# A change to a kernel

A Trainium2 kernel in Tile for eight cores. Each change is traced through the code before it is run; then its result is given, and at the end why.

## The inputs

From the reference program:

~~~python
D_MODEL = 1024
BATCH = 1
SEQ = 256
DEPTH = 1
MEM_LEN = 256
MOBA_HEADS = 8
MOBA_HEAD_DIM = 64
MOBA_BLOCK = 256
MOBA_TOPK = 3
MOBA_Q_CHUNK = 32
RET_HEADS = 4
RET_QK_DIM = 128
RET_V_DIM = 128
RET_CHUNK = 128
ROPE_BASE = 10000.0
MEM_HEADS = 4
MEM_HEAD_DIM = 128
REL_BUCKETS = 32
REL_MAX_DIST = 2048
D_FF = 2816
CONV_WIDTH = 3
EPS = 1e-6
NEG_INF = -1e30
MOBA_W = MOBA_HEADS * MOBA_HEAD_DIM
RET_QK_W = RET_HEADS * RET_QK_DIM
RET_V_W = RET_HEADS * RET_V_DIM
MEM_W = MEM_HEADS * MEM_HEAD_DIM
IN_SIZES = (MOBA_W, MOBA_W, MOBA_W, RET_QK_W, RET_QK_W, RET_V_W, RET_V_W, MEM_W, D_MODEL, D_MODEL, D_MODEL)
IN_SPLIT_AT = tuple(int(s) for s in np.cumsum(IN_SIZES)[:-1])
D_IN = int(sum(IN_SIZES))
kernel_name = "hybrid_moba_retention_memory_block"
_drawn_inputs = setup_float32
def setup_float32(seed: int = 0) -> dict:
    key = jax.random.key(0)
    ks = jax.random.split(key, 18)
    f32 = jnp.float32
    L = DEPTH
    def dense(k, shape, fan_in):
        return jax.random.normal(k, shape, f32) * fan_in ** -0.5
    def gain(k, shape):
        return 1.0 + 0.02 * jax.random.normal(k, shape, f32)
    return {
        "x": jax.random.normal(ks[0], (BATCH, SEQ, D_MODEL), f32),
        "mem": jax.random.normal(ks[1], (BATCH, MEM_LEN, D_MODEL), f32),
        "g_mix": gain(ks[2], (L, D_MODEL)),
        "w_in": dense(ks[3], (L, D_MODEL, D_IN), D_MODEL),
        "rel_bias": 0.5 * jax.random.normal(ks[4], (REL_BUCKETS, MOBA_HEADS), f32),
        "ret_gn_gain": gain(ks[5], (L, RET_V_W)),
        "g_mem": gain(ks[6], (L, D_MODEL)),
        "w_mem_kv": dense(ks[7], (L, D_MODEL, 2 * MEM_W), D_MODEL),
        "w_br_attn": dense(ks[8], (L, MOBA_W, D_MODEL), MOBA_W),
        "w_br_ret": dense(ks[9], (L, RET_V_W, D_MODEL), RET_V_W),
        "w_br_mem": dense(ks[10], (L, MEM_W, D_MODEL), MEM_W),
        "w_out": dense(ks[11], (L, D_MODEL, D_MODEL), D_MODEL),
        "g_ffn": gain(ks[12], (L, D_MODEL)),
        "w_up": dense(ks[13], (L, D_MODEL, 2 * D_FF), D_MODEL),
        "conv_w": dense(ks[14], (L, CONV_WIDTH, 2 * D_FF), CONV_WIDTH),
        "conv_b": 0.02 * jax.random.normal(ks[15], (L, 2 * D_FF), f32),
        "w_down": dense(ks[16], (L, D_FF, D_MODEL), D_FF),
        "g_final": gain(ks[17], (D_MODEL,)),
    }
def setup_float32(seed=0):
    import zlib
    import numpy as np
    out = dict(_drawn_inputs(seed))
    spreads = {}
    factors = {'g_mix': 3.677,
     'ret_gn_gain': 7.899,
     'g_mem': 8.0,
     'g_ffn': 13.132,
     'conv_b': 12.597,
     'g_final': 8.229,
     'rel_bias': 2.822}
    for name, (base, spread) in spreads.items():
        noise = np.random.default_rng([zlib.crc32(name.encode()), seed]).standard_normal(out[name].shape)
        drawn = base * np.exp(spread * noise) if base else spread * noise
        out[name] = jnp.asarray(drawn.astype(out[name].dtype))
    for name, factor in factors.items():
        out[name] = (out[name] * factor).astype(out[name].dtype)
    return out
def setup_inputs():
    return {k: jnp.asarray(v).astype(jnp.bfloat16) for k, v in setup_float32(0).items()}
~~~

## The kernel

This version passes the check below. Lines that stand in the diff are not repeated here, as marked.

~~~python
import math
import numpy as np
import ml_dtypes
import concourse.bass as bass
from concourse import mybir
BF = mybir.dt.bfloat16
F32 = mybir.dt.float32
AF = mybir.ActivationFunctionType
OP = mybir.AluOpType
AX = mybir.AxisListType
EPS = 1e-6
GROUP = [list(range(8))]
def input_shard_spec():
    r8 = ("core_a", "core_b", "hbm")
    return {
        "rel_bias": (None, r8),
        "w_br_attn": (None, None, r8),
        "w_br_ret": (None, None, r8),
        "w_br_mem": (None, None, r8),
        "w_out": (None, None, r8),
        "g_ffn": (None, r8),
        "w_down": (None, None, r8),
        "g_final": (r8,),
    }
def _bf(a):
    return np.ascontiguousarray(np.asarray(a, np.float32).astype(ml_dtypes.bfloat16))
def _constants():
    ident = np.eye(128, dtype=np.float32)
    half = 64
    inv = 10000.0 ** (-np.arange(half, dtype=np.float32) / half)
    ang = np.arange(256, dtype=np.float32)[:, None] * inv[None, :]
# ... lines 32 to 38 stand in the diff
    dec = np.zeros((4, 128, 384), np.float32)
    for h in range(4):
        d0 = np.where(i >= j, np.exp(lg[h] * np.maximum(i - j, 0)), 0.0)
        d1 = np.where(i[:, :128] >= j, np.exp(lg[h] * np.maximum(i[:, :128] - j, 0)), 0.0)
        dec[h] = np.concatenate([d0, d1], 1) * (128 ** -0.5)
    onehot = np.zeros((33, 512), np.float32)
    for jj in range(511):
        d = jj - 255
        if d < 0:
            onehot[32, jj] = -1e30
            continue
        if d < 16:
            b = d
        else:
            b = 16 + int(np.float32(np.log(np.float32(d) / np.float32(16))) / np.float32(math.log(128.0)) * np.float32(16))
            b = min(b, 31)
        onehot[b, jj] = 1.0
    onehot[32, 511] = -1e30
    return _bf(ident), _bf(rot), _bf(dec), _bf(onehot)
def kernel(tc, ins, outs):
    nc = tc.nc
    out = outs[0]
    ident_np, rot_np, dec_np, onehot_np = _constants()
    ident_d = nc.inline_tensor(ident_np, "c_ident")
    rot_d = nc.inline_tensor(rot_np, "c_rot")
    dec_d = nc.inline_tensor(dec_np, "c_dec")
    onehot_d = nc.inline_tensor(onehot_np, "c_onehot")
    pid = nc.partition_id()
    is_ret = pid < 4
    role = pid // 4
    head = pid % 4
    w_in = ins["w_in"][0]
    w_kv = ins["w_mem_kv"][0]
    from contextlib import ExitStack
    with ExitStack() as st:
        cp = st.enter_context(tc.sbuf_pool(name="cp", bufs=1))
        wk = st.enter_context(tc.sbuf_pool(name="wk", bufs=2))
        dr = st.enter_context(tc.tile_pool(name="dr", bufs=1, space=bass.MemoryType.DRAM))
        pst = st.enter_context(tc.psum_pool(name="pst", bufs=2))
        psm = st.enter_context(tc.psum_pool(name="psm", bufs=6))
        def T(shape, dt, name, pool=cp):
            return pool.tile(shape, dt, name=name)
        def PT(name):
# ... lines 82 to 145 stand in the diff
                out=wu[:, :, s, :],
                in_=ins["w_up"][0][:, bass.ds(pid * 352 + 2816 * s, 352)].rearrange("(k p) c -> p k c", p=128),
# ... lines 148 to 166 stand in the diff
        nc.vector.tensor_scalar(gf32[:], gf[:], 0.5, None, OP.mult)
        ident2 = T([128, 128], BF, "ident2")
        nc.vector.tensor_scalar(ident2[:], ident[:], 2.0, None, OP.mult)
        onesb = T([128, 1], BF, "onesb")
        nc.vector.memset(onesb[:], 1.0)
        epsc = T([128, 1], F32, "epsc")
        nc.vector.memset(epsc[:], EPS)
        ones8 = T([8, 128], F32, "ones8")
        nc.vector.memset(ones8[:], 1.0)
        ya_all = T([64, 8, 256], BF, "ya_all")
        yr_all = T([128, 8, 256], BF, "yr_all")
        mg_all = T([128, 8, 256], BF, "mg_all")
        h_all = T([128, 8, 256], BF, "h_all")
        ss_all = T([8, 256], F32, "ss_all")
        a_all = [T([128, 8, 256], BF, f"a_all{i}") for i in range(2)] + [T([96, 8, 256], BF, "a_all2")]
        f_all = T([128, 8, 264], BF, "f_all")
        cc = st.enter_context(
            tc.collective(
                replica_groups=GROUP,
                shared_outs=[t[:] for t in (ya_all, yr_all, mg_all, h_all, ss_all, *a_all, f_all)],
                sems=9,
            )
        )
        sems = list(cc.sems)
        def bcast(dst, src, pat):
            s = sems.pop(0)
            inc = cc.remote_dma_broadcast_einops(dst, src, remote_sem=s, repeat=pat)
            cc.wait_inc(s, inc, acquire=[dst])
        bps = PM("bps")
        relb = T([33, 128], BF, "relb")
        nc.vector.tensor_copy(relb[:], relx[:, 0:1].to_broadcast([33, 128]))
        nc.tensor.matmul(bps[:], lhsT=relb[:], rhs=oneh[:], start=True, stop=True)
# ... lines 199 to 235 stand in the diff
                    k = q * 2 + k2
# ... lines 237 to 243 stand in the diff
                    k = q * 2 + k2
                    if k2 == 0:
# ... lines 246 to 253 stand in the diff
        def proj_N(ps, w, xt, m):
            for k in range(8):
                nc.tensor.matmul(ps, lhsT=xt[:, k, m * 128 : m * 128 + 128], rhs=w(k), start=(k == 0), stop=(k == 7))
        qk = PM("qk")
# ... lines 258 to 277 stand in the diff
        for m in range(2):
            s = PM("s")
            n = 128 * (m + 1)
            nc.tensor.matmul(s[:, 0:n], lhsT=qT[:, m * 128 : m * 128 + 128], rhs=kT[:, 0:n], start=True, stop=False)
# ... lines 282 to 288 stand in the diff
        pT = T([128, 384], BF, "pT")
        nc.vector.tensor_copy(pT[:], tpa[:, 0:384])
        yps = PM("yps")
        nc.tensor.matmul(yps[0:64, 0:256], lhsT=va[:, 0, :], rhs=pT[:, 0:256], start=True, stop=False)
        nc.tensor.matmul(yps[0:64, 128:256], lhsT=va[:, 1, :], rhs=pT[:, 256:384], start=False, stop=True)
        yaT = T([64, 256], BF, "yaT")
        nc.vector.tensor_copy(yaT[:], yps[0:64, 0:256])
        bcast(ya_all[:], yaT[:], "R p f -> S p R f")
# ... lines 297 to 324 stand in the diff
            sd = T([128, 384], BF, "sd")
            nc.vector.tensor_tensor(sd[:], sp[:, 0:384], dec[:], OP.mult)
            yp = PM("ryp")
# ... lines 328 to 364 stand in the diff
                    nc.tensor.transpose(tpm[:, kt * 256 + m * 128 : kt * 256 + m * 128 + 128], pm[:, m, kt * 128 : kt * 128 + 128], ident[:])
            pmT = T([128, 512], BF, "pmT")
            nc.vector.tensor_copy(pmT[:], tpm[:, 0:512])
            yp = PM("myp")
            for kt in range(2):
                nc.tensor.matmul(yp[:, 0:256], lhsT=vr[:, kt, :], rhs=pmT[:, kt * 256 : kt * 256 + 256], start=(kt == 0), stop=(kt == 1))
            nc.vector.tensor_copy(yT[:], yp[:, 0:256])
        bcast(yr_all[:], yT[:], "R p f -> S p R f")
        tz = T([128, 3, 256], BF, "tz")
# ... lines 374 to 380 stand in the diff
        m0 = T([128, 256], F32, "m0")
        nc.vector.scalar_tensor_tensor(m0[:], tz[:, 0, :], 1.0, pa[:, 0:256], OP.add, OP.mult)
        prm = PM("prm")
        for b in range(2):
            for r in range(4):
                nc.tensor.matmul(prm[:, b * 256 : b * 256 + 256], lhsT=wbr[:, b * 4 + r, :], rhs=yr_all[:, b * 4 + r, :], start=(r == 0), stop=(r == 3))
        m12 = T([128, 2, 256], F32, "m12")
        nc.vector.scalar_tensor_tensor(m12[:], tz[:, 1:3, :], 1.0, prm[:].rearrange("p (b f) -> p b f", b=2), OP.add, OP.mult)
        nc.vector.tensor_tensor(m0[:], m0[:], m12[:, 0, :], OP.add)
        mg = T([128, 256], BF, "mg")
        nc.vector.tensor_tensor(mg[:], m0[:], m12[:, 1, :], OP.add)
        bcast(mg_all[:], mg[:], "R p f -> S p R f")
        hp = PM("hp")
        for m in range(2):
            nc.tensor.matmul(hp[:, m * 128 : m * 128 + 128], lhsT=xr[:, m, :], rhs=ident2[:], start=(m == 0), stop=False, skip_group_check=True)
        for r in range(8):
            nc.tensor.matmul(hp[:, 0:256], lhsT=wo[:, r, :], rhs=mg_all[:, r, :], start=False, stop=(r == 7), skip_group_check=True)
        hg = T([128, 256], BF, "hg")
        nc.vector.tensor_scalar(hg[:], hp[:, 0:256], gf32[:], None, OP.mult)
        bcast(h_all[:], hg[:], "R p f -> S p R f")
        hsq = T([128, 256], BF, "hsq")
        nc.scalar.activation(hsq[:], hp[:, 0:256], AF.Square, scale=0.5 / 32.0)
        ssp = PM("ssp")
        nc.tensor.matmul(ssp[0:1, 0:256], lhsT=onesb[:], rhs=hsq[:], start=True, stop=True)
        ssr = T([1, 256], F32, "ssr")
        nc.vector.tensor_copy(ssr[:], ssp[0:1, 0:256])
        bcast(ss_all[:], ssr[:], "R p f -> S (R p) f")
        hT = T([128, 256], BF, "hT")
        nc.scalar.activation(hT[:], hp[:, 0:256], AF.Copy, scale=0.5)
        cps = PT("cps")
        cws = T([128, 3, 8], F32, "cws")
        for i in range(3):
            n = 128 if i < 2 else 96
            src = cw[:, 0:256].rearrange("e (p i) -> e i p", i=2)[:, i, :] if i < 2 else cw[:, 256:352]
            nc.tensor.transpose(cps[0:n, i * 8 : i * 8 + 8], src, ident[0:8, 0:8])
            nc.vector.tensor_copy(cws[0:n, i, :], cps[0:n, i * 8 : i * 8 + 8])
        rps = PM("rps")
        nc.tensor.matmul(rps[:, 0:256], lhsT=ones8[:], rhs=ss_all[:], start=True, stop=True)
        rstd = T([128, 256], F32, "rstd")
        nc.scalar.activation(rstd[:], rps[:, 0:256], AF.Sqrt, bias=epsc[:])
        nc.vector.reciprocal(rstd[:], rstd[:])
        ub = [[T([128, 258], BF, f"ub{s}{i}") for i in range(3)] for s in range(2)]
        for s in range(2):
            for i in range(3):
                nc.gpsimd.memset(ub[s][i][:, 0:2], 0.0)
        for i in range(3):
            n = 128 if i < 2 else 96
            cs = []
            for s in range(2):
                up = PM("up")
                for k in range(8):
                    w = wu[:, k, s, 0:256].rearrange("d (p i) -> d i p", i=2)[:, i, :] if i < 2 else wu[:, k, s, 256:352]
                    nc.tensor.matmul(up[0:n, 0:256], lhsT=w, rhs=h_all[:, k, :], start=(k == 0), stop=(k == 7))
                u = ub[s][i]
                nc.vector.tensor_tensor(u[0:n, 2:258], up[0:n, 0:256], rstd[0:n, :], OP.mult)
                c0 = wk.tile([128, 256], F32, name=f"c0{s}")
                nc.scalar.activation(c0[0:n, :], u[0:n, 0:256], AF.Identity, scale=cws[0:n, i, s * 4 : s * 4 + 1], bias=cws[0:n, i, s * 4 + 3 : s * 4 + 4])
                c1 = wk.tile([128, 256], F32, name=f"c1{s}")
                nc.vector.scalar_tensor_tensor(c1[0:n, :], u[0:n, 1:257], cws[0:n, i, s * 4 + 1 : s * 4 + 2], c0[0:n, :], OP.mult, OP.add)
                c2 = wk.tile([128, 256], F32, name=f"c2{s}")
                nc.vector.scalar_tensor_tensor(c2[0:n, :], u[0:n, 2:258], cws[0:n, i, s * 4 + 2 : s * 4 + 3], c1[0:n, :], OP.mult, OP.add)
                cs.append(c2)
            ge = wk.tile([128, 256], F32, name="ge")
            nc.scalar.activation(ge[0:n, :], cs[0][0:n, :], AF.Gelu)
            ac = T([n, 256], BF, f"ac{i}")
            nc.vector.tensor_tensor(ac[:], ge[0:n, :], cs[1][0:n, :], OP.mult)
            bcast(a_all[i][:], ac[:], "R p f -> S p R f")
        dp = PM("dp")
        for m in range(2):
            sl = slice(m * 128, m * 128 + 128)
            nc.tensor.matmul(dp[:, sl], lhsT=hT[:, sl], rhs=ident[:], start=(m == 0), stop=False, skip_group_check=True)
        for i in range(3):
            for r in range(8):
                for m in range(2):
                    sl = slice(m * 128, m * 128 + 128)
                    w = wd[:, r, i, :] if i < 2 else wd2[:, r, :]
                    nc.tensor.matmul(dp[:, sl], lhsT=a_all[i][:, r, sl], rhs=w, start=False, stop=(i == 2 and r == 7), skip_group_check=True)
        msg = T([128, 264], BF, "msg")
        sq2 = T([128, 2], F32, "sq2")
        for m in range(2):
            junk2 = wk.tile([128, 128], F32, name="junk2")
            nc.scalar.activation(junk2[:], dp[:, m * 128 : m * 128 + 128], AF.Square, scale=1.0 / 32.0, accum_out=sq2[:, m : m + 1])
            nc.vector.tensor_tensor(msg[:, m * 128 : m * 128 + 128], dp[:, m * 128 : m * 128 + 128], gfin[:], OP.mult)
        nc.vector.memset(msg[:, 260:264], 0.0)
        nc.vector.tensor_copy(msg[:, 256:258], sq2[:])
        nc.vector.tensor_tensor(msg[:, 258:260], sq2[:], msg[:, 256:258], OP.subtract)
        bcast(f_all[:], msg[:], "R p f -> S p R f")
# ... lines 468 to 474 stand in the diff
            if m == 0:
                nc.vector.tensor_scalar(o[:], src, rsf[:, m : m + 1], None, OP.mult)
                nc.sync.dma_start(out=out[0, 0:128, :], in_=o[:].rearrange("p r c -> p (r c)"))
            else:
                nc.scalar.activation(o[:], src, AF.Copy, scale=rsf[:, m : m + 1])
                nc.scalar.dma_start(out=out[0, 128:256, :], in_=o[:].rearrange("p r c -> p (r c)"))
~~~

## The check

Each version is built for the chip and then run in the instruction-level simulator with its race detector on. The run must end, and the outputs must be finite and agree with the reference within bounds. A version can fail by a data race, a semaphore race, a deadlock, NaN or inf, wrong values, a read of memory that it has not written, or a refusal by the build. The simulator fills memory that was never written with NaN and refuses most reads of bytes that still belong to an earlier tile. Tile gives a tile its slot at its first write; tiles of one tag take their slots in the order in which the code first writes them, while other ready work may be reordered; a deadlock over slots is found when the kernel is built.

## Change 1, to the kernel above

~~~diff
--- before.py
+++ after.py
@@ -32,7 +32,7 @@
     cos, sin = np.cos(ang).T, np.sin(ang).T
     cos = np.concatenate([cos, cos], 0)
     sin = np.concatenate([sin, -sin], 0)
-    rot = np.concatenate([cos, cos, sin, sin], 1)
+    rot = np.concatenate([cos, sin], 1)
     lg = np.log1p(-np.power(2.0, -5.0 - np.arange(4, dtype=np.float32)))
     j = np.arange(128)[:, None]
     i = np.arange(256)[None, :]
@@ -82,64 +82,68 @@
             return pst.tile([128, 1024], BF, name=name, tag="tp")
         def PM(name):
             return psm.tile([128, 512], F32, name=name, tag="mm")
-        ident = T([128, 128], BF, "ident")
-        nc.scalar.dma_start(out=ident[:], in_=ident_d[:])
         relx = T([33, 1], BF, "relx")
         nc.vector.memset(relx[:], 1.0)
-        nc.scalar.dma_start(out=relx[0:32, :], in_=ins["rel_bias"][:, :])
+        nc.gpsimd.dma_start(out=relx[0:32, :], in_=ins["rel_bias"][:, :])
         oneh = T([33, 512], BF, "oneh")
-        nc.scalar.dma_start(out=oneh[:], in_=onehot_d[:])
+        nc.gpsimd.dma_start(out=oneh[:], in_=onehot_d[:])
+        ident = T([128, 128], BF, "ident")
+        nc.sync.dma_start(out=ident[:], in_=ident_d[:])
         x_sb = [T([128, 1024], BF, f"x{m}") for m in range(2)]
         for m in range(2):
             nc.sync.dma_start(out=x_sb[m][:], in_=ins["x"][0, m * 128 : (m + 1) * 128, :])
         gm = T([128, 2, 8], BF, "gm")
-        nc.scalar.dma_start(out=gm[:, 0, :], in_=ins["g_mix"][0].rearrange("(p k) -> p k", k=8))
-        nc.scalar.dma_start(out=gm[:, 1, :], in_=ins["g_mem"][0].rearrange("(p k) -> p k", k=8))
+        nc.sync.dma_start(out=gm[:, 0, :], in_=ins["g_mix"][0].rearrange("(p k) -> p k", k=8))
+        nc.gpsimd.dma_start(out=gm[:, 1, :], in_=ins["g_mem"][0].rearrange("(p k) -> p k", k=8))
         def wload(eng, dst, src, cond=None):
             kw = {} if cond is None else dict(cond=cond)
-            eng.dma_start(out=dst, in_=src.rearrange("(p k) c -> p k c", k=8), **kw)
+            eng.dma_start(out=dst, in_=src, **kw)
+        def pk(w):
+            return w.rearrange("(p k) c -> p k c", k=8)
         wa = T([128, 8, 3, 64], BF, "wa")
         for s in range(3):
-            wload(nc.sync, wa[:, :, s, :], w_in[:, bass.ds(pid * 64 + 512 * s, 64)])
+            wload(nc.sync, wa[:, :, s, :], pk(w_in[:, bass.ds(pid * 64 + 512 * s, 64)]))
         m_sb = [T([128, 1024], BF, f"m{m}") for m in range(2)]
         for m in range(2):
-            nc.sync.dma_start(out=m_sb[m][:], in_=ins["mem"][0, m * 128 : (m + 1) * 128, :], cond=role)
+            wload(nc.sync, m_sb[m][:], ins["mem"][0, m * 128 : (m + 1) * 128, :], role)
         wq = T([128, 8, 128], BF, "wq")
-        wload(nc.sync, wq[:], w_in[:, bass.ds(pid * 128 + role * 1536 + 1536, 128)])
+        wload(nc.sync, wq[:], pk(w_in[:, bass.ds(pid * 128 + role * 1536 + 1536, 128)]))
         wkr = T([128, 8, 128], BF, "wkr")
         wvr = T([128, 8, 128], BF, "wvr")
         wgr = T([128, 8, 128], BF, "wgr")
         wkm = T([128, 8, 128], BF, "wkm")
         wvm = T([128, 8, 128], BF, "wvm")
-        wload(nc.sync, wkr[:], w_in[:, bass.ds(head * 128 + 2048, 128)], cond=is_ret)
-        wload(nc.sync, wkm[:], w_kv[:, bass.ds(head * 128, 128)], cond=role)
-        wload(nc.sync, wvr[:], w_in[:, bass.ds(head * 128 + 2560, 128)], cond=is_ret)
-        wload(nc.sync, wvm[:], w_kv[:, bass.ds(head * 128 + 512, 128)], cond=role)
-        wload(nc.sync, wgr[:], w_in[:, bass.ds(head * 128 + 3072, 128)], cond=is_ret)
-        rot = T([128, 1024], BF, "rot")
-        nc.scalar.dma_start(out=rot[:], in_=rot_d[:], cond=is_ret)
+        rot = T([128, 512], BF, "rot")
         dec = T([128, 384], BF, "dec")
-        nc.scalar.dma_start(out=dec[:], in_=dec_d[bass.ds(head, 1), :, :].rearrange("o p f -> (o p) f"), cond=is_ret)
+        wload(nc.sync, wkr[:], pk(w_in[:, bass.ds(head * 128 + 2048, 128)]), is_ret)
+        wload(nc.sync, wkm[:], pk(w_kv[:, bass.ds(head * 128, 128)]), role)
+        wload(nc.sync, rot[:], rot_d[:], is_ret)
+        wload(nc.sync, wvr[:], pk(w_in[:, bass.ds(head * 128 + 2560, 128)]), is_ret)
+        wload(nc.sync, wvm[:], pk(w_kv[:, bass.ds(head * 128 + 512, 128)]), role)
+        wload(nc.sync, dec[:], dec_d[bass.ds(head, 1), :, :].rearrange("o p f -> (o p) f"), is_ret)
+        wload(nc.sync, wgr[:], pk(w_in[:, bass.ds(head * 128 + 3072, 128)]), is_ret)
         gn = T([128, 1], BF, "gn")
-        nc.scalar.dma_start(out=gn[:], in_=ins["ret_gn_gain"][0][bass.ds(head * 128, 128)].rearrange("(p o) -> p o", o=1))
+        nc.gpsimd.dma_start(out=gn[:], in_=ins["ret_gn_gain"][0][bass.ds(head * 128, 128)].rearrange("(p o) -> p o", o=1))
         wz = T([128, 8, 3, 128], BF, "wz")
         for b in range(3):
-            wload(nc.sync, wz[:, :, b, :], w_in[:, bass.ds(pid * 128 + 4096 + 1024 * b, 128)])
-        xr = T([128, 2, 128], BF, "xr")
-        nc.sync.dma_start(out=xr[:], in_=ins["x"][0][:, bass.ds(pid * 128, 128)].rearrange("(m p) c -> p m c", p=128))
+            wload(nc.sync, wz[:, :, b, :], pk(w_in[:, bass.ds(pid * 128 + 4096 + 1024 * b, 128)]))
         wba = T([64, 8, 128], BF, "wba")
         nc.sync.dma_start(out=wba[:], in_=ins["w_br_attn"][0].rearrange("(h p) c -> p h c", p=64))
         wbr = T([128, 8, 128], BF, "wbr")
         nc.sync.dma_start(out=wbr[:, 0:4, :], in_=ins["w_br_ret"][0].rearrange("(h p) c -> p h c", p=128))
         nc.sync.dma_start(out=wbr[:, 4:8, :], in_=ins["w_br_mem"][0].rearrange("(h p) c -> p h c", p=128))
+        xr = T([128, 2, 128], BF, "xr")
+        nc.sync.dma_start(out=xr[:], in_=ins["x"][0][:, bass.ds(pid * 128, 128)].rearrange("(m p) c -> p m c", p=128))
         wo = T([128, 8, 128], BF, "wo")
         nc.sync.dma_start(out=wo[:], in_=ins["w_out"][0].rearrange("(h p) c -> p h c", p=128))
         gf = T([128, 1], BF, "gf")
-        nc.scalar.dma_start(out=gf[:], in_=ins["g_ffn"][0].rearrange("(p o) -> p o", o=1))
+        nc.gpsimd.dma_start(out=gf[:], in_=ins["g_ffn"][0].rearrange("(p o) -> p o", o=1))
         cw = T([8, 352], BF, "cw")
         for s in range(2):
-            nc.scalar.dma_start(out=cw[s * 4 : s * 4 + 3, :], in_=ins["conv_w"][0][:, bass.ds(pid * 352 + 2816 * s, 352)])
-            nc.scalar.dma_start(out=cw[s * 4 + 3 : s * 4 + 4, :], in_=ins["conv_b"][:, bass.ds(pid * 352 + 2816 * s, 352)])
+            nc.gpsimd.dma_start(out=cw[s * 4 : s * 4 + 3, :], in_=ins["conv_w"][0][:, bass.ds(pid * 352 + 2816 * s, 352)])
+            nc.gpsimd.dma_start(out=cw[s * 4 + 3 : s * 4 + 4, :], in_=ins["conv_b"][:, bass.ds(pid * 352 + 2816 * s, 352)])
+        gfin = T([128, 128], BF, "gfin")
+        nc.gpsimd.dma_start(out=gfin[:], in_=ins["g_final"][:].rearrange("(o c) -> o c", o=1).to_broadcast([128, 128]))
         wu = T([128, 8, 2, 352], BF, "wu")
         for s in range(2):
             nc.sync.dma_start(
@@ -148,19 +152,13 @@
             )
         wd = T([128, 8, 2, 128], BF, "wd")
         wd2 = T([96, 8, 128], BF, "wd2")
-        for r in range(8):
-            nc.sync.dma_start(
-                out=wd[:, r, :, :],
-                in_=ins["w_down"][0][352 * r : 352 * r + 256, :].rearrange("(p i) c -> p i c", i=2),
-            )
-        nc.sync.dma_start(
-            out=wd2[:],
-            in_=ins["w_down"][0].rearrange("(r j) c -> j r c", j=352)[256:352, :, :],
-        )
-        gfin = T([128, 128], BF, "gfin")
-        nc.scalar.dma_start(out=gfin[:], in_=ins["g_final"][:].rearrange("(o c) -> o c", o=1).to_broadcast([128, 128]))
+        wdv = ins["w_down"][0].rearrange("(r j) c -> r j c", j=352)
+        nc.sync.dma_start(out=wd[:].rearrange("p r i c -> p r (i c)"), in_=wdv[:, 0:256, :].rearrange("r (p i) c -> p r (i c)", i=2))
+        nc.sync.dma_start(out=wd2[:], in_=wdv[:, 256:352, :].rearrange("r j c -> j r c"))
         gm32 = T([128, 2, 8], F32, "gm32")
         nc.vector.tensor_copy(gm32[:], gm[:])
+        ident32 = T([128, 128], F32, "ident32")
+        nc.vector.tensor_copy(ident32[:], ident[:])
         gn32 = T([128, 1], F32, "gn32")
         nc.vector.tensor_scalar(gn32[:], gn[:], 0.5, None, OP.mult)
         gf32 = T([128, 1], F32, "gf32")
@@ -199,37 +197,16 @@
         bsb = T([128, 512], BF, "bsb")
         nc.vector.tensor_copy(bsb[:], bps[:])
         bdr = dr.tile([128 * 512], BF, name="bdr")
-        nc.scalar.dma_start(out=bdr[:].rearrange("(p f) -> p f", p=128), in_=bsb[:])
+        nc.gpsimd.dma_start(out=bdr[:].rearrange("(p f) -> p f", p=128), in_=bsb[:])
         toep = T([128, 384], BF, "toep")
-        nc.scalar.dma_start(out=toep[:, 0:256], in_=bdr[0 : 128 * 511].rearrange("(p f) -> p f", f=511)[:, 255:511])
-        nc.scalar.dma_start(out=toep[:, 256:384], in_=bdr[0 : 128 * 511].rearrange("(p f) -> p f", f=511)[:, 255:383])
-        I32 = mybir.dt.int32
-        def rsqrt_cols(dst, src, nm):
-            n = src.shape[1]
-            v = T([128, n], F32, nm + "_v")
-            nc.vector.tensor_scalar(v[:], src, EPS, None, OP.add)
-            ii = T([128, n], I32, nm + "_i")
-            nc.vector.tensor_scalar(ii[:], v[:].bitcast(I32), 1, None, OP.logical_shift_right)
-            y = T([128, n], I32, nm + "_y")
-            nc.vector.tensor_scalar(y[:], ii[:], -1, 0x5F3759DF, OP.mult, OP.add)
-            yf = y[:].bitcast(F32)
-            a = T([128, n], F32, nm + "_a")
-            for it in range(3):
-                nc.vector.tensor_tensor(a[:], yf, yf, OP.mult)
-                nc.vector.scalar_tensor_tensor(a[:], a[:], -0.5, v[:], OP.mult, OP.mult)
-                nc.vector.scalar_tensor_tensor(dst if it == 2 else yf, a[:], 1.5, yf, OP.add, OP.mult)
+        nc.gpsimd.dma_start(out=toep[:, 0:256], in_=bdr[0 : 128 * 511].rearrange("(p f) -> p f", f=511)[:, 255:511])
+        nc.gpsimd.dma_start(out=toep[:, 256:384], in_=bdr[0 : 128 * 511].rearrange("(p f) -> p f", f=511)[:, 255:383])
+        def rsqrt_cols(dst, src):
+            nc.gpsimd.tensor_scalar(dst, src, EPS, -0.5, OP.add, OP.pow)
         def norm_transpose(src, gi, nm):
             dstT = T([128, 8, 256], BF, nm + "T")
             ss = T([128, 2], F32, nm + "ss")
             rs = T([128, 2], F32, nm + "rs")
-            xs = []
-            for m in range(2):
-                junk = wk.tile([128, 1024], BF, name="junk")
-                nc.scalar.activation(junk[:], src[m][:], AF.Square, scale=1.0 / 32.0, accum_out=ss[:, m : m + 1])
-                rsqrt_cols(rs[:, m : m + 1], ss[:, m : m + 1], f"{nm}r{m}")
-                xn = T([128, 1024], BF, f"{nm}n{m}")
-                nc.vector.tensor_scalar(xn[:], src[m][:], rs[:, m : m + 1], None, OP.mult)
-                xs.append(xn)
             for q in range(4):
                 tp = PT("tp")
                 for k2 in range(2):
@@ -237,7 +214,7 @@
                     for m in range(2):
                         nc.tensor.transpose(
                             tp[:, k2 * 256 + m * 128 : k2 * 256 + m * 128 + 128],
-                            xs[m][:].rearrange("t (p k) -> t k p", k=8)[:, k, :],
+                            src[m][:].rearrange("t (p k) -> t k p", k=8)[:, k, :],
                             ident[:],
                         )
                 for k2 in range(2):
@@ -246,8 +223,20 @@
                         nc.scalar.activation(dstT[:, k, :], tp[:, k2 * 256 : k2 * 256 + 256], AF.Copy, scale=gm32[:, gi, k : k + 1])
                     else:
                         nc.vector.tensor_scalar(dstT[:, k, :], tp[:, k2 * 256 : k2 * 256 + 256], gm32[:, gi, k : k + 1], None, OP.mult)
-            return dstT
-        xT = norm_transpose(x_sb, 0, "x")
+            junk = wk.tile([128, 1024], BF, name="junk")
+            nc.scalar.activation(junk[:], src[0][:], AF.Square, scale=1.0 / 32.0, accum_out=ss[:, 0:1])
+            junkb = wk.tile([128, 1024], BF, name="junkb")
+            nc.vector.scalar_tensor_tensor(junkb[:], src[1][:], 1.0 / 1024.0, src[1][:], OP.mult, OP.mult, accum_out=ss[:, 1:2])
+            rsqrt_cols(rs[:], ss[:])
+            rps = PM(nm + "rp")
+            rb = T([128, 2, 128], F32, nm + "rb")
+            nc.gpsimd.tensor_copy(rb[:], rs[:].unsqueeze(2).to_broadcast([128, 2, 128]))
+            for m in range(2):
+                nc.tensor.matmul(rps[:, m * 128 : m * 128 + 128], lhsT=rb[:, m, :], rhs=ident32[:], start=True, stop=True)
+            rbc = T([128, 256], F32, nm + "rbc")
+            nc.scalar.activation(rbc[:], rps[:, 0:256], AF.Copy)
+            return dstT, rs, rbc
+        xT, xrs, xbc = norm_transpose(x_sb, 0, "x")
         def proj_T(ps, w, xt):
             for k in range(8):
                 nc.tensor.matmul(ps, lhsT=w(k), rhs=xt[:, k, :], start=(k == 0), stop=(k == 7))
@@ -258,20 +247,24 @@
         proj_T(qk[:, 0:256], lambda k: wa[:, k, 0:2, :], xT)
         qT = T([64, 256], BF, "qT")
         kT = T([64, 256], BF, "kT")
-        nc.scalar.activation(qT[:], qk[0:64, 0:256], AF.Copy, scale=0.125)
-        nc.vector.tensor_copy(kT[:], qk[64:128, 0:256])
+        nc.vector.scalar_tensor_tensor(qT[:], qk[0:64, 0:256], 0.125, xbc[0:64, :], OP.mult, OP.mult)
+        nc.vector.tensor_tensor(kT[:], qk[64:128, 0:256], xbc[64:128, :], OP.mult)
         va = T([128, 2, 64], BF, "va")
         vps = PM("vps")
         for m in range(2):
             proj_N(vps[:, m * 64 : m * 64 + 64], lambda k: wa[:, k, 2, :], xT, m)
-        nc.vector.tensor_copy(va[:], vps[:, 0:128].rearrange("p (m c) -> p m c", m=2))
+        for m in range(2):
+            nc.scalar.activation(va[:, m, :], vps[:, m * 64 : m * 64 + 64], AF.Copy, scale=xrs[:, m : m + 1])
         def softmax(ps, n, scale, dst, nm):
             mx = T([128, 1], F32, nm + "mx")
             nc.vector.reduce_max(mx[:], ps, axis=AX.X)
-            nc.vector.tensor_scalar(mx[:], mx[:], -scale, None, OP.mult)
+            if scale is None:
+                nc.vector.tensor_scalar(mx[:], mx[:], -1.0, None, OP.mult)
+            else:
+                nc.vector.scalar_tensor_tensor(mx[:], mx[:], -1.0, scale, OP.mult, OP.mult)
             sm = T([128, 1], F32, nm + "sm")
             p = T([128, n], BF, nm + "p")
-            nc.scalar.activation(p[:], ps, AF.Exp, bias=mx[:], scale=scale, accum_out=sm[:])
+            nc.scalar.activation(p[:], ps, AF.Exp, bias=mx[:], scale=1.0 if scale is None else scale, accum_out=sm[:])
             nc.vector.reciprocal(sm[:], sm[:])
             nc.vector.tensor_scalar(dst, p[:], sm[:], None, OP.mult)
         pn = T([128, 384], BF, "pn")
@@ -282,7 +275,7 @@
             nc.tensor.matmul(s[:, 0:128], lhsT=toep[:, m * 128 : m * 128 + 128], rhs=ident[:], start=False, stop=(m == 0))
             if m == 1:
                 nc.tensor.matmul(s[:, 128:256], lhsT=toep[:, 256:384], rhs=ident[:], start=False, stop=True)
-            softmax(s[:, 0:n], n, 1.0, pn[:, 0:128] if m == 0 else pn[:, 128:384], f"sa{m}")
+            softmax(s[:, 0:n], n, None, pn[:, 0:128] if m == 0 else pn[:, 128:384], f"sa{m}")
         tpa = PT("tpa")
         for b in range(3):
             nc.tensor.transpose(tpa[:, b * 128 : b * 128 + 128], pn[:, b * 128 : b * 128 + 128], ident[:])
@@ -297,28 +290,29 @@
         yT = T([128, 256], BF, "yT")
         qT2 = T([128, 512], BF, "qT2")
         vr = T([128, 2, 128], BF, "vr")
+        ps = PM("rqk")
+        proj_T(ps[:, 0:256], lambda k: wq[:, k, :], xT)
         guard = tc.If(is_ret)
         with guard as arm:
-            ps = PM("rqk")
-            proj_T(ps[:, 0:256], lambda k: wq[:, k, :], xT)
-            proj_T(ps[:, 256:512], lambda k: wkr[:, k, :], xT)
+            rotx = T([128, 2, 256], F32, "rotx")
+            for e in range(2):
+                nc.vector.tensor_tensor(rotx[:, e, :], rot[:, e * 256 : e * 256 + 256], xbc[:], OP.mult)
             t1 = T([128, 512], F32, "t1")
             t2 = T([128, 512], F32, "t2")
-            nc.vector.tensor_tensor(t1[:], ps[:], rot[:, 0:512], OP.mult)
-            nc.vector.tensor_tensor(t2[0:64, :], ps[64:128, :], rot[64:128, 512:1024], OP.mult)
-            nc.vector.tensor_tensor(t2[64:128, :], ps[0:64, :], rot[0:64, 512:1024], OP.mult)
-            nc.vector.tensor_tensor(qT2[:], t1[:], t2[:], OP.add)
+            def rotary(e):
+                c = slice(e * 256, e * 256 + 256)
+                nc.vector.tensor_tensor(t1[:, c], ps[:, c], rotx[:, 0, :], OP.mult)
+                nc.vector.tensor_tensor(t2[0:64, c], ps[64:128, c], rotx[64:128, 1, :], OP.mult)
+                nc.vector.tensor_tensor(t2[64:128, c], ps[0:64, c], rotx[0:64, 1, :], OP.mult)
+                nc.vector.tensor_tensor(qT2[:, c], t1[:, c], t2[:, c], OP.add)
+            rotary(0)
+            proj_T(ps[:, 256:512], lambda k: wkr[:, k, :], xT)
+            rotary(1)
             vps2 = PM("rv")
             gps = PM("rg")
             for m in range(2):
                 proj_N(vps2[:, m * 128 : m * 128 + 128], lambda k: wvr[:, k, :], xT, m)
-            nc.scalar.activation(vr[:], vps2[:, 0:256].rearrange("p (m c) -> p m c", m=2), AF.Copy)
-            for m in range(2):
-                proj_N(gps[:, m * 128 : m * 128 + 128], lambda k: wgr[:, k, :], xT, m)
-            tg = T([128, 256], F32, "tg")
-            nc.scalar.activation(tg[:], gps[:, 0:256], AF.Tanh, scale=0.5)
-            gg = T([128, 256], F32, "gg")
-            nc.vector.scalar_tensor_tensor(gg[:], tg[:], 1.0, gps[:, 0:256], OP.add, OP.mult)
+                nc.scalar.activation(vr[:, m, :], vps2[:, m * 128 : m * 128 + 128], AF.Copy, scale=xrs[:, m : m + 1])
             sp = PM("rs")
             nc.tensor.matmul(sp[:, 0:256], lhsT=qT2[:, 256:384], rhs=qT2[:, 0:256], start=True, stop=True)
             nc.tensor.matmul(sp[:, 256:384], lhsT=qT2[:, 384:512], rhs=qT2[:, 128:256], start=True, stop=True)
@@ -328,37 +322,49 @@
             nc.tensor.matmul(yp[:, 0:128], lhsT=sd[:, 0:128], rhs=vr[:, 0, :], start=True, stop=True)
             nc.tensor.matmul(yp[:, 128:256], lhsT=sd[:, 128:256], rhs=vr[:, 0, :], start=True, stop=False)
             nc.tensor.matmul(yp[:, 128:256], lhsT=sd[:, 256:384], rhs=vr[:, 1, :], start=False, stop=True)
+            mv = T([128, 2, 2], F32, "mv")
+            for m in range(2):
+                bst = T([128, 6], F32, f"bst{m}")
+                nc.vector.bn_stats(bst[:], yp[:, m * 128 : m * 128 + 128])
+                nc.vector.bn_aggr(mv[:, m, :], bst[:])
+            rsd = T([128, 2], F32, "rsd")
+            rsqrt_cols(rsd[:], mv[:, :, 1])
+            nc.gpsimd.tensor_tensor(rsd[:], rsd[:], xrs[:], OP.mult)
+            xh = T([128, 2], F32, "xh")
+            nc.vector.tensor_scalar(xh[:], xrs[:], 0.5, None, OP.mult)
             tpr = PT("tpr")
-            for m in range(2):
-                bst = T([128, 6], F32, f"bst{m}")
-                mv = T([128, 2], F32, f"mv{m}")
-                rsd = T([128, 1], F32, f"rsd{m}")
-                ym = yp[:, m * 128 : m * 128 + 128]
-                nc.vector.bn_stats(bst[:], ym)
-                nc.vector.bn_aggr(mv[:], bst[:])
-                rsqrt_cols(rsd[:], mv[:, 1:2], f"gr{m}")
+            tg = T([128, 256], F32, "tg")
+            gg = T([128, 256], F32, "gg")
+            for m in range(2):
+                sl = slice(m * 128, m * 128 + 128)
+                proj_N(gps[:, sl], lambda k: wgr[:, k, :], xT, m)
+                nc.scalar.activation(tg[:, sl], gps[:, sl], AF.Tanh, scale=xh[:, m : m + 1])
+                nc.vector.scalar_tensor_tensor(gg[:, sl], tg[:, sl], 1.0, gps[:, sl], OP.add, OP.mult)
+            for m in range(2):
+                sl = slice(m * 128, m * 128 + 128)
                 yn = T([128, 128], F32, f"yn{m}")
-                nc.vector.tensor_scalar(yn[:], ym, mv[:, 0:1], rsd[:], OP.subtract, OP.mult)
+                nc.vector.tensor_scalar(yn[:], yp[:, sl], mv[:, m, 0:1], rsd[:, m : m + 1], OP.subtract, OP.mult)
                 yg = T([128, 128], BF, f"yg{m}")
-                nc.vector.tensor_tensor(yg[:], yn[:], gg[:, m * 128 : m * 128 + 128], OP.mult)
-                nc.tensor.transpose(tpr[:, m * 128 : m * 128 + 128], yg[:], ident[:])
+                nc.vector.tensor_tensor(yg[:], yn[:], gg[:, sl], OP.mult)
+                nc.tensor.transpose(tpr[:, sl], yg[:], ident[:])
             nc.vector.tensor_scalar(yT[:], tpr[:, 0:256], gn32[:], None, OP.mult)
         with arm.Else():
-            mT = norm_transpose(m_sb, 1, "m")
-            ps = PM("mqk")
-            proj_T(ps[:, 0:256], lambda k: wq[:, k, :], xT)
+            mT, mrs, mbc = norm_transpose(m_sb, 1, "m")
+            nc.scalar.activation(qT2[:, 0:256], ps[:, 0:256], AF.Copy)
             proj_T(ps[:, 256:512], lambda k: wkm[:, k, :], mT)
-            nc.scalar.activation(qT2[:], ps[:], AF.Copy)
+            nc.vector.tensor_tensor(qT2[:, 256:512], ps[:, 256:512], mbc[:], OP.mult)
+            xsc = T([128, 2], F32, "xsc")
+            nc.vector.tensor_scalar(xsc[:], xrs[:], 128 ** -0.5, None, OP.mult)
             vps2 = PM("mv")
             for m in range(2):
                 proj_N(vps2[:, m * 128 : m * 128 + 128], lambda k: wvm[:, k, :], mT, m)
-            nc.scalar.activation(vr[:], vps2[:, 0:256].rearrange("p (m c) -> p m c", m=2), AF.Copy)
+                nc.scalar.activation(vr[:, m, :], vps2[:, m * 128 : m * 128 + 128], AF.Copy, scale=mrs[:, m : m + 1])
             sp = PM("ms")
             pm = T([128, 2, 256], BF, "pm")
             for m in range(2):
                 nc.tensor.matmul(sp[:, m * 256 : m * 256 + 256], lhsT=qT2[:, m * 128 : m * 128 + 128], rhs=qT2[:, 256:512], start=True, stop=True)
             for m in range(2):
-                softmax(sp[:, m * 256 : m * 256 + 256], 256, 128 ** -0.5, pm[:, m, :], f"sm{m}")
+                softmax(sp[:, m * 256 : m * 256 + 256], 256, xsc[:, m : m + 1], pm[:, m, :], f"sm{m}")
             tpm = PT("tpm")
             for kt in range(2):
                 for m in range(2):
@@ -374,7 +380,9 @@
         for b in range(3):
             zp = PM("zp")
             proj_T(zp[:, 0:256], lambda k: wz[:, k, b, :], xT)
-            nc.scalar.activation(tz[:, b, :], zp[:, 0:256], AF.Tanh, scale=0.5)
+            zs = wk.tile([128, 256], F32, name="zs")
+            nc.vector.tensor_tensor(zs[:], zp[:, 0:256], xbc[:], OP.mult)
+            nc.scalar.activation(tz[:, b, :], zs[:], AF.Tanh, scale=0.5)
         pa = PM("pa")
         for r in range(8):
             nc.tensor.matmul(pa[:, 0:256], lhsT=wba[:, r, :], rhs=ya_all[:, r, :], start=(r == 0), stop=(r == 7))
@@ -468,7 +476,7 @@
         ssf = T([128, 2], F32, "ssf")
         nc.vector.reduce_sum(ssf[:], f_all[:, :, 256:260].rearrange("p r (a m) -> p m r a", m=2), axis=AX.XY)
         rsf = T([128, 2], F32, "rsf")
-        rsqrt_cols(rsf[:], ssf[:], "fr")
+        rsqrt_cols(rsf[:], ssf[:])
         for m in range(2):
             o = T([128, 8, 128], BF, f"o{m}")
             src = f_all[:, :, m * 128 : m * 128 + 128]
~~~

### Trace

1. The hunks, in order.
 - Constants: `rot` shrinks from four 256-column blocks to two.
 - Loads: the small ones move to `nc.gpsimd`, the rest to `nc.sync`; `wload` loses its rearrange and `pk` takes it over; `rot` tile 1024→512.
 - `w_down`: eight DMAs into `wd` become one, and `wd2` gets a new view; `ident32` is new.
 - `rsqrt_cols`: the bit trick becomes one GpSimd `add, pow`.
 - `norm_transpose`: transposes raw `src`; returns `rs` and `rbc`; new PSUM tile under tag `mm`.
 - Attention: `qT`, `kT`, `va` take the row scale; `softmax` takes a scale operand.
 - Retention and memory arms: `ps` is written before the `If`; `rotx`, `rotary`, joint `mv`, `xh`, `xsc`.
 - `zs` before the branch-gate tanh; the last `rsqrt_cols` call loses its name argument.

2. `rot`. `cos` and `sin` are each [128,256], so `rot` is [128,512] and the DMA shapes match. `rotx[:, 0, :]` is cos times `xbc`, `rotx[:, 1, :]` sin times `xbc`. The old code read rows 64:128 of columns 512:1024, which held sin twice; the new one reads `rotx[64:128, 1, :]` for q and again for k. Signs and halves are unchanged. `rot` is loaded under `is_ret` and read only in the `If` arm.

3. Loads. Every `w_in` and `w_kv` slice is wrapped in `pk`, while `m_sb`, `rot` and `dec` pass plain views whose shapes equal their tiles. The fourth positional argument lands in `cond`. No moved load transposes or changes dtype (inputs, constants and tiles are bf16), so a GpSimd queue or an SP queue is legal. `bdr` is written by one GpSimd DMA and read by two more. Does queue order suffice? The Trainium skill's DMA page says it does not; `bdr` is a tile, so Tile supplies the semaphore wait between them.

4. `wd`. `w_down` is sharded on its last axis eight ways, so a core sees [2816,128]; `wdv` is [8,352,128]. Taking 0:256 and splitting `(p i)` with i=2 gives p=128. Can `(i c)` merge? The i step is one row of 128 elements, exactly the c count, if the shard is stored densely in the core's own HBM. Element (p, r, i, c) is row 352r+2p+i, as in the old slices. `wd2` takes rows 352r+256+j, as before. Each side has three dims; 128·8=1024 runs of 512 B over 16 engines is 64 each, far below 65,535.

5. `rsqrt_cols`. Inputs are `ss`, `mv[:, :, 1]` and `ssf`, all SBUF, so GpSimd never touches PSUM. (v+1e-6)^-0.5 is positive-base and finite. Shapes: `ss` [128,2], `mv[:, :, 1]` [128,2] at step 2, `ssf` [128,2]. All three call sites pass two arguments. `ss` column 0 comes from ACT's `accum_out`, column 1 from the Vector instruction's; x·(1/1024)·x summed equals ACT's (x/32)² summed. Both columns are fp32, so the bf16 `junkb` does not lower the sum's precision.

6. The row broadcast. `rb[t, m, j]` = rs[t, m], written by GpSimd from a zero-step read. The matmul gives out[j, n] = Σ_t rb[t,m,j]·I[t,n] = rs[n, m], on every partition j. Columns m·128+n therefore hold token m·128+n's factor. `ident32` is written by Vector before this. Both matmuls have `start=True` in one bank; the second clears the first's bits, not its data, as the Trainium skill's PSUM page states, and nothing accumulates after.

7. Every consumer of the now unscaled `xT`. q and k of attention: `xbc` on columns, with 0.125 kept, before the bias from `toep` is added, correct. V: rows are tokens, `scale=xrs[:, m:m+1]`. Retention q, k: `rotx`; V: `xrs`. Gate g: tanh(0.5·rs·g) through `xh`, while (tg+1)·g lacks rs; `rsd` is multiplied by `xrs`, and `yn·gg` restores it for the same token row. Memory q: left raw, and `xsc` = rs·128^-0.5 scales the score row, whose partitions are queries of block m. Memory k uses `mbc`, v `mrs`. Gates: `zs`. None is missed.

8. `softmax`. With `scale=None` the bias is −max and the scale 1.0. With `xsc` the bias is −max·scale through a [128,1] tensor operand, and Exp takes the same column. The scale is positive, so the maximum stays the maximum and the exponent stays at most about 0.

9. Bank and slot use. Does holding `ps` across the `If` starve tag `mm`, which has 6 slots? In the retention arm the first writes come in the order rv, rs, ryp, rg: four plus `ps`, five. In the memory arm: mrp, mv, ms, myp, again four plus `ps`. Earlier tiles (bps, xrp, qk, vps, s, s, yps) have all their readers before or beside, with no reader behind a later tile of the tag. Five of six closes it. Tag `tp` has 2 slots; its uses are sequential.

10. Interleaving inside `ps`. `rotary(0)` reads columns 0:256, then PE writes 256:512 in the same bank. An unordered overlap would collide; Tile serializes same-bank access by two engines, in code order. The new `start=True` keeps the q data, and q is read before it anyway. `vps2` and `gps` alternate PE writes with ACT or Vector reads likewise; each reader takes a half whose group has stopped.

11. Operand rules. `kT` reads PSUM 64:128 and `xbc[64:128]`: one PSUM tensor, one SBUF tensor. `t2` and `gg` likewise have one of each. `rsd` in place on GpSimd is per-partition, so no Q7 core reads another's rows. `rb` copies are per-partition too.

12. Names. `mv` in `cp` meets only a PSUM tile named `mv` in another pool. The tags `m0` of `m_sb[0]` and the later `m0` share one slot in `cp`; `m_sb[0]`'s last readers are still in the `Else` arm, before `m0` is written. `junk`, `junkb` and `zs` have two slots; the third `zs` waits for its first reader, the tanh of trip 0. Growth in SBUF is a few KiB (`junkb` 4 KiB and others, against 8 KiB of `xn` removed), so no sum is needed.

13. The weighing. No certain fault stands. The riskiest new access is the row scale reaching all consumers of raw `xT`, closed for the gate by `nc.gpsimd.tensor_tensor(rsd[:], rsd[:], xrs[:], OP.mult)`. The remaining doubt is builder acceptance: `pow` on GpSimd, `accum_out` on the Vector form, and the `(i c)` merge. The forecast is a pass.

Verdict before the run: it passes the check (chance of passing: 82 in 100).

### Result

The version was refused by the build.

~~~text
AssertionError: tensor_scalar on nc.gpsimd: op0=add and op1=pow must each be one of bypass, add, subtract, mult, max, min, is_equal, is_gt, is_ge, is_le, is_lt, the Pool engine's TENSOR_SCALAR op set (neuron-cc: NCC_IXCG966 "Instruction engine check failed (Pool)"; a bit-vector op pair is a Vector-engine-only form there, NCC_IBIR766). not_equal and the bit-vector ops run on nc.vector.tensor_scalar; divide, pow, mod and abs_max on neither engine's tensor_scalar
~~~

## Trying a fix

The build refuses a `tensor_scalar` on `nc.gpsimd` with op0=add and op1=pow: pow is in neither the Pool engine's op set nor the Vector engine's. The one printed line with that pair is `nc.gpsimd.tensor_scalar(dst, src, EPS, -0.5, OP.add, OP.pow)`, which the change put in place of the shift and Newton steps. Step 13 named `pow` only as a doubt. The fault serves every call, on `ss`, `mv[:, :, 1]` and `ssf`, so the helper is the place to mend. Moving `pow` to `nc.vector` would be refused too. A repair has to supply (v + EPS)^-0.5 from accepted operations for two columns at once, with two arguments. The former Vector arithmetic does so without an activation table; shared two-slot `wk` tiles replace the dropped name argument. No other printed line uses `pow`.

~~~diff
--- before.py
+++ after.py
@@ -202,6 +202,19 @@
         nc.gpsimd.dma_start(out=toep[:, 0:256], in_=bdr[0 : 128 * 511].rearrange("(p f) -> p f", f=511)[:, 255:511])
         nc.gpsimd.dma_start(out=toep[:, 256:384], in_=bdr[0 : 128 * 511].rearrange("(p f) -> p f", f=511)[:, 255:383])
+        I32 = mybir.dt.int32
         def rsqrt_cols(dst, src):
-            nc.gpsimd.tensor_scalar(dst, src, EPS, -0.5, OP.add, OP.pow)
+            n = src.shape[1]
+            v = wk.tile([128, n], F32, name="rq_v")
+            nc.vector.tensor_scalar(v[:], src, EPS, None, OP.add)
+            ii = wk.tile([128, n], I32, name="rq_i")
+            nc.vector.tensor_scalar(ii[:], v[:].bitcast(I32), 1, None, OP.logical_shift_right)
+            y = wk.tile([128, n], I32, name="rq_y")
+            nc.vector.tensor_scalar(y[:], ii[:], -1, 0x5F3759DF, OP.mult, OP.add)
+            yf = y[:].bitcast(F32)
+            a = wk.tile([128, n], F32, name="rq_a")
+            for it in range(3):
+                nc.vector.tensor_tensor(a[:], yf, yf, OP.mult)
+                nc.vector.scalar_tensor_tensor(a[:], a[:], -0.5, v[:], OP.mult, OP.mult)
+                nc.vector.scalar_tensor_tensor(dst if it == 2 else yf, a[:], 1.5, yf, OP.add, OP.mult)
         def norm_transpose(src, gi, nm):
             dstT = T([128, 8, 256], BF, nm + "T")
~~~

The helper now issues only the Vector operations that the earlier, passing kernel used, so the refused pair is gone. New are four small tags in `wk`, two slots each, reused across calls and inside the arms; every call's readers end within the call, so no slot cycle forms. The main risk is a second refusal that this one hid, such as `accum_out` on the Vector form, the zero-step GpSimd copy or the `(i c)` merge. A pass is more likely than not. Chance of passing: 80 in 100.

The patched version passed the check.

The run confirms that the refusal is gone and that no second fault hid behind it; the patched version was not run on a chip. The patch cures the fault for the check. It gives up the GpSimd placement of the inverse root and keeps the two-column calls. "neither the Pool engine's op set nor the Vector engine's" is too wide: the message speaks of `tensor_scalar` alone. `AF.Sqrt` with `reciprocal`, as for `rstd`, would also avoid `pow`, but no run here tried it.

## Why change 1 failed

An instruction form takes only the operations in its engine's set for that form, and both op slots are tested; the build's message is the source. Values, shapes and memory space play no part. Before the change `rsqrt_cols` issued only Vector forms that the build had accepted: `add`, `logical_shift_right`, `mult` and three Newton trips.

On a chip. The build refuses this version, so no program exists and nothing reaches a chip.

The trace in hindsight. Step 5 went wrong. It met the deciding line and tested memory space, sign, shapes and argument counts, but not whether `OP.pow` is an operation of a Pool `tensor_scalar`; "Inputs are `ss`, `mv[:, :, 1]` and `ssf`, all SBUF, so GpSimd never touches PSUM" answers another question. Step 11, on operand rules, passed over it too, and step 13 named `pow` on GpSimd only as remaining doubt and still forecast a pass.

The printed code held a hint: the old inverse square root avoided a power operation, `rstd` uses `AF.Sqrt` with `reciprocal`, and no `OP.pow` appears in the printed lines before the change. That made the operation worth a check; the message gives the op set itself. The other two doubts of step 13, `accum_out` on the Vector form and the `(i c)` merge, stand in the patched version, which passed.

Step 1 is also inexact on the loads: `ident` and the small `gm[:, 0, :]` move to `nc.sync`, not to `nc.gpsimd`. This has no part in the refusal.

To carry over. When a change replaces arithmetic by an operation that the passing kernel's printed lines never used on that engine in that instruction form, check that operation against what the engine's instruction form accepts, for each of its op slots, apart from shapes and memory.
